# A change to a kernel

A Trainium2 kernel in raw Bass. Each change is traced through the code before it is run; then its result is given, and at the end why.

## The inputs

From the reference program:

~~~python
D_MODEL = 2048
BATCH = 1
SEQ = 256
DEPTH = 1
HEAD_DIM = 128
SB_HEADS = 6
SB_BLOCK = 128
DIL_GROUPS = ((128, 1), (512, 4), (2048, 16))
DIL_HEADS_PER_GROUP = 2
DIL_HEADS = DIL_HEADS_PER_GROUP * len(DIL_GROUPS)
GLA_HEADS = 4
GLA_DK = 128
GLA_DV = 256
GLA_GATE_RANK = 16
GLA_GATE_TAU = 16.0
GLA_CHUNK = 64
N_BRANCH = 3
D_FF = -(-8 * D_MODEL // (3 * 256)) * 256
N_MOD = 6
EPS = 1e-6
SB_W = SB_HEADS * HEAD_DIM
DIL_W = DIL_HEADS * HEAD_DIM
DIL_OUT_W = DIL_HEADS_PER_GROUP * HEAD_DIM
GLA_QK_W = GLA_HEADS * GLA_DK
GLA_V_W = GLA_HEADS * GLA_DV
IN_SPLITS = (SB_W, SB_W, SB_W, DIL_W, DIL_W, DIL_W, GLA_QK_W, GLA_QK_W, GLA_V_W, GLA_V_W, GLA_GATE_RANK, N_BRANCH * D_MODEL)
IN_WIDTH = sum(IN_SPLITS)
D_MIX = D_MODEL
ATT_HEADS = (D_MIX // 2) // HEAD_DIM
D_ATT = ATT_HEADS * HEAD_DIM
D_RNN = D_MIX - D_ATT
RNN_BLOCKS = 8
RNN_BLOCK = D_RNN // RNN_BLOCKS
CONV_WIDTH = 4
LRU_C = 8.0
Q_BLOCK = 128
COL_Q = 0
COL_K = COL_Q + D_ATT
COL_V = COL_K + D_ATT
def setup_inputs(seed=0):
    out = dict(first_inputs(seed))
    for name, value in second_inputs(seed + 1).items():
        if name != "x":
            out[name + "_2"] = value
    return out
def setup_inputs(seed=0):
    import zlib
    import numpy as np
    out = dict(_drawn_inputs(seed))
    spreads = {}
    factors = {'norm2_gain': 3.123,
     'sb_q_gain': 8.0,
     'sb_k_gain': 8.0,
     'dil_q_gain': 8.0,
     'dil_k_gain': 8.0,
     'b_gla_a': 8.0,
     'gla_out_gain': 8.0,
     'q_norm_2': 6.019,
     'k_norm_2': 8.0,
     'b_rec_gate_2': 8.0,
     'b_in_gate_2': 7.652,
     'ffn_norm_2': 3.129,
     'ple_norm_2': 8.0}
    for name, (base, spread) in spreads.items():
        noise = np.random.default_rng([zlib.crc32(name.encode()), seed]).standard_normal(out[name].shape)
        drawn = base * np.exp(spread * noise) if base else spread * noise
        out[name] = __import__('jax').numpy.asarray(drawn.astype(out[name].dtype))
    for name, factor in factors.items():
        out[name] = (out[name] * factor).astype(out[name].dtype)
    return out
~~~

## The kernel

This version passes the check below. Parts that the changes do not touch are left out, as marked.

~~~python
import concourse.bass as bass
from concourse import mybir
from contextlib import ExitStack
import numpy as np
F32 = mybir.dt.float32
F32R = mybir.dt.float32r
I32 = mybir.dt.int32
ACT = mybir.ActivationFunctionType
ALU = mybir.AluOpType
AX = mybir.AxisListType
P = 128
D = 2048
TB = 2
DC = D // P
COLS = 512
# ... lines 16 to 32 left out
PROJ2_QKV, F_COLS = 3072, 8
PROJ2 = 5120
V_BADA, V_N1, V_N2, V_MIX, V_PLE, V_CB, V_BR, V_BI, V_LAM, V_CW = 0, 96, 112, 128, 144, 160, 168, 176, 184, 192
V_SBQ, V_SBK, V_DQ, V_DK, V_FQ, V_FK, V_GG, V_C = 224, 225, 226, 227, 228, 229, 230, 232
# ... lines 37 to 43 stand in the diff
def shape_constants():
    c = np.zeros((P, C_ALL), np.float32)
    i = np.arange(P)[:, None]
    j = np.arange(P)[None, :]
    c[:, C_ID:C_ID + P] = i == j
    c[:, C_U:C_U + P] = np.where(i >= j, 1.0, 0.0)
    c[:, C_STRICT:C_STRICT + P] = i < j
    c[:, C_STRICTNEG:C_STRICTNEG + P] = np.where(i < j, 0.0, BIG_NEG)
    c[:, C_CAUSNEG:C_CAUSNEG + P] = np.where(j <= i, 0.0, BIG_NEG)
# ... lines 53 to 61 left out
    for slot in range(2):
        for g in range(3):
            head = g * 2 + slot
            slope = np.float32(2.0 ** (-8.0 * (head + 1) / n_heads))
            dil = DILATION[g]
            def bias(t, s):
                d = t - s
                ok = (d >= 0) & (d % dil == 0) & (d // dil <= 128)
                return np.where(ok, -slope * d, BIG_NEG)
            at = C_DIL + (slot * 3 + g) * 384
            c[:, at:at + 128] = bias(i, j)
# ... lines 73 to 82 stand in the diff
def program(nc, I, out):
    ctx = ExitStack()
    with ctx:
        def sb(name, shape, dt=F32):
            return ctx.enter_context(nc.sbuf_tensor(name, shape, dt))
        sems = {}
        def S(name):
            if name not in sems:
                sems[name] = ctx.enter_context(nc.semaphore(name))
            return sems[name]
        raw = sb("raw", [P, 8, 2, COLS])
        whi = sb("whi", [P, 4, 2, COLS], F32R)
        wlo = sb("wlo", [P, 4, 2, COLS], F32R)
        ahi = sb("ahi", [P, DC, TB * P], F32R)
        alo = sb("alo", [P, DC, TB * P], F32R)
# ... lines 98 to 101 left out
        big = sb("big", [P, TB * PROJ1])
# ... lines 103 to 105 left out
        def over_big(name, at, shape):
            return nc.alloc_sbuf_tensor_at(name, shape, F32R, offset=big_at + 4 * at)
# ... lines 108 to 111 left out
        gain_ffn2 = sb("gain_ffn2", [P, DC])
# ... lines 113 to 119 left out
        bank = [ctx.enter_context(nc.psum_tensor(f"bank{i}", [P, COLS], F32)) for i in range(8)]
        xf = xres[:].rearrange("p b n -> p (b n)")
        def region(base, off, n):
            return base[:, off:off + n]
# ... lines 124 to 127 left out
        tile_used = S("tile_used")
        evac_act = S("evac_act")
        evac_dve = S("evac_dve")
# ... lines 131 to 133 left out
        T_ADA = 24 * 8
# ... lines 135 to 146 left out
            def step(self, ins):
                ins.then_inc(self.sem, 1)
                self.n += 1
                self.eng.wait_ge(self.sem, self.n)
# ... lines 151 to 160 left out
        t_moe = t_out2 + 4 * 8
        t_ple = t_moe + 4 * 12 * 8
# ... lines 163 to 167 left out
        n_moe = n_out2 + 4
        n_ple = n_moe + 48
        def drive(eng, groups, tiles, tile, events=None, follow=None, prologue=True, ahead=4, single=False):
            events = events or {}
            if prologue:
                for k in range(ahead):
                    tile(k, 0, 0)
            def body(g, par, last):
                for k in range(ahead, tiles + ahead):
                    if k < tiles:
                        tile(k, g, par)
                    elif not last:
                        tile(k - tiles, g + 1, 1 - par)
                    elif follow:
                        follow(k - tiles)
                    if k in events:
                        events[k](g, par)
            if single:
                with eng.Fori(0, groups - 1) as i:
                    body(i, 0, False)
                body(groups - 1, 0, True)
                return
            pairs = (groups - 1) // 2
            if pairs > 0:
                with eng.Fori(0, pairs) as i:
                    body(i * 2, 0, False)
                    body(i * 2 + 1, 1, False)
            for g in range(2 * pairs, groups):
                body(g, g % 2, g == groups - 1)
# ... lines 197 to 215 left out
        br_v = [nat(I["w_br_sb"]), nat(I["w_br_dil"]), nat(I["w_br_gla"])]
        BR_TILES = (3, 1, 4)
        ffn_in_v = I["w_ffn_in"].rearrange("(k p) (h n) -> p k h n", p=P, h=2)
        ffn_out_v = nat(I["w_ffn_out"])
# ... lines 220 to 228 stand in the diff
        def _(sp):
            def slot_free(t, r):
                if isinstance(r, int):
                    if t + 8 * r >= 8:
# ... lines 233 to 247 left out
            for tile_no, at, name, k in rows:
                sp.dma_start(vrows[at:at + k, tile_no * P:(tile_no + 1) * P], r1(name, k)).then_inc(S("small_landed"), 16)
            sp.dma_start(vrows[96:128, P:2 * P], I["conv_w_2"].rearrange("w (k p) -> (w k) p", p=P))\
              .then_inc(S("small_landed"), 16)
            sp.dma_start(gain_ffn2[:], I["ffn_norm_2"].rearrange("(p k) -> p k", k=DC)).then_inc(S("small_landed"), 16)
# ... lines 253 to 278 left out
            def ffn_in_tile(t, s, part, r=0):
                slot_free(t, r)
                for half, sem in ((0, landed), (1, landed_up)):
                    sp.dma_start(raw[:, t % 8, :, half * HID:(half + 1) * HID],
                                 ffn_in_v[:, 2 * s:2 * s + 2, half, bass.ds(part * HID, HID)]).then_inc(sem[t % 8], 16)
# ... lines 284 to 308 left out
            sp.wait_ge(moe_dve, DVE_ORDER)
            base = [sp.value_load(first_expert[0:1, r:r + 1], min_val=0, max_val=24) for r in range(4)]
# ... lines 311 to 328 left out
            for g in range(4):
                sp.wait_ge(evac_dve, 2 + n_ple + 2 * g + 2)
# ... lines 331 to 336 left out
        proj2 = big[:, 0:TB * PROJ2].rearrange("p (b n) -> p b n", b=TB)
        T2 = TB * PROJ2
        side1 = region(big, 3072, DC * 16).rearrange("p (k n) -> p k n", k=DC)
        side2 = region(big, 3072, DC * 8).rearrange("p (k n) -> p k n", k=DC)
# ... lines 341 to 354 stand in the diff
                                                            T2 + 4736, T2 + 4864)
        side_t = {1: region(xf, 1280, 256), 2: region(big, T2, 256), 3: region(big, 5376, 256)}
        R_RXP, R_W = T2, T2 + 2080
        @block.gpsimd
        def _(pool):
# ... lines 360 to 366 left out
            for j in range(2):
                at = C_DIL + j * 3 * 384
# ... lines 369 to 396 left out
        junk = region(big, N_JUNK, D)
        xn = region(big, N_XN, TB * D).rearrange("p (b n) -> p b n", b=TB)
        htmp = region(big, 14336, 4 * TB * P).rearrange("p (r n) -> p r n", r=4)
        gate_bc = {"g1": region(big, 12288, D), "g2": region(big, 4096, D)}
        gate_dg = region(big, 8192, D)
        ysum = region(big, 0, TB * D).rearrange("p (b n) -> p b n", b=TB)
        gsig = region(big, TB * D, 3 * TB * COLS).rearrange("p (i b n) -> p i b n", i=3, b=TB)
        ymul = region(big, TB * D + 3 * TB * COLS, TB * COLS).rearrange("p (b n) -> p b n", b=TB)
# ... lines 405 to 411 stand in the diff
            "y": dict(no=1, src=ysum, gain=None, bias=None, norm=False),
            "n2": dict(no=2, stats=1, src=xres, gain=geff, bias=modt[:, 48:64], norm=True),
            "n3": dict(no=3, stats=2, src=xres, gain=vec[:, V_MIX:V_MIX + 16], bias=None, norm=True),
# ... lines 415 to 421 stand in the diff
                return proj1, h * DH, 768 + h * DH, 1536 + h * DH
            if kind == "dil":
                return proj1, 2304 + h * DH, 3072 + h * DH, 3840 + h * DH
# ... lines 425 to 487 left out
        def _(pe):
            mm = nc.tensor.matmul
            def products(t, r, parts, banks, first, last, slot=None, toks=(slice(0, P), slice(P, 2 * P))):
# ... lines 491 to 499 left out
                ins.then_inc(tile_used, 1)
            def group_free(n):
                pe.wait_ge(evac_act, n + 1)
                pe.wait_ge(evac_dve, n + 1)
# ... lines 504 to 522 left out
            def gate_broadcast(key):
                pe.wait_ge(S("gate_gd"), DC * GATE_NO[key])
# ... lines 525 to 711 left out
            for h in range(GLA_HEADS):
                pe.wait_ge(S("gl_qkm"), h + 1)
                for c in range(4):
                    b, rows = c // 2, slice(64 * (c % 2), 64 * (c % 2) + 64)
                    tok = slice(c * 64, (c + 1) * 64)
# ... lines 717 to 721 left out
            for c in range(4):
                b, rows = c // 2, slice(64 * (c % 2), 64 * (c % 2) + 64)
                tok = slice(c * 64, (c + 1) * 64)
# ... lines 725 to 745 left out
            plan, base = [], 0
# ... lines 747 to 752 left out
            def branch_tile(k, g, par):
# ... lines 754 to 757 left out
                if first:
                    pe.wait_ge(evac_act, g * 6 + (n_branch + j))
                    pe.wait_ge(evac_dve, g * 6 + (n_branch + j))
# ... lines 761 to 774 left out
            def hidden_rounds(t0, n0, parts, rnd, prefix, q0, first=None):
# ... lines 776 to 780 left out
                def turn(g, par):
                    pe.wait_ge(evac_dve, rnd * 12 + g + (n0 + 3))
# ... lines 783 to 856 left out
            one = group_one
            pe.wait_ge(S("table_landed"), 16)
            pe.wait_ge(moe_dve, DVE_ONE)
            C = bank[0]
            mm(C[:, 0:4], ones[:, 0:P], one[:, 0], start=True, stop=False)
            mm(C[:, 0:4], ones[:, 0:P], one[:, 1], start=False, stop=True)
            mm(C[:, 4:8], strict_tri, one[:, 0], start=True, stop=True)
# ... lines 864 to 907 stand in the diff
                        group_free(n0 + g)
                    products(t0 + k, g, [(xhi, xlo, 2 * k), (xhi, xlo, 2 * k + 1)], (2 * par, 2 * par + 1),
                             k == 0, k == 7, toks=x_toks)
                def turn(g, par):
                    pe.wait_ge(evac_dve, g + (n0 + 3))
                    for c in range(2):
                        for b in range(nb):
                            ins = nc.tensor.transpose(bank[4][:, c * 256 + b * P:c * 256 + (b + 1) * P],
                                                      hid[:, b, c * P:(c + 1) * P], ident[:])
                    ins.then_inc(S("hidT"), 1)
                def down_tile(i):
                    g, k = divmod(i, 8)
                    if k == 0:
                        group_free(n0 + 8 + g)
                    if i == 7:
# ... lines 923 to 942 stand in the diff
            for k in range(2):
                for b in range(TB):
                    ins = nc.tensor.transpose(bank[3][:, k * 256 + b * P:k * 256 + (b + 1) * P],
# ... lines 946 to 959 left out
        def _(act):
            A = nc.scalar.activation
            chain = Chain(act, "act_chain")
            def split_item(t, r, u, ru):
                act.wait_ge(landed[t % 8], r * 16 + 16 * (t // 8 + 1))
                act.wait_ge(tile_used, ru * 8 + (u + 1))
                A(whi[:, u % 4], raw[:, t % 8], ACT.Copy).then_inc(hi_ready, 1)
            def split_hi(t, r, up=False):
                act.wait_ge(landed[t % 8], r * 16 + 16 * (t // 8 + 1))
                if up is not False:
                    act.wait_ge(landed_up[t % 8], up)
                act.wait_ge(tile_used, r * 8 + (t - T_ADA + 1))
                A(whi[:, t % 4], raw[:, t % 8], ACT.Copy).then_inc(hi_ready, 1)
            def split_moe(t, r):
                act.wait_ge(landed[t % 8 - t % 2], r * 16 + 16 * (t // 8 + 1))
                act.wait_ge(landed[t % 8 - t % 2 + 1], r * 16 + 16 * (t // 8 + 1))
                act.wait_ge(tile_used, r * 8 + (t - T_ADA + 1))
                A(whi[:, t % 4].rearrange("p k (h n) -> p k h n", h=2),
                  pair_tile(t), ACT.Copy).then_inc(hi_ready, 1)
            def gemm_split(t0):
                return lambda k, g, par: split_hi(t0 + k, g)
            def side_hi(src, n, name, count):
                act.wait_ge(S(name), count)
                A(side_parts(n)[0], src, ACT.Copy).then_inc(S("side_hi"), 1)
# ... lines 984 to 1011 left out
            def gate_broadcast(key):
                for q in range(4):
                    act.wait_ge(S("gate_gb"), 4 * (GATE_NO[key] - 1) + q + 1)
                    A(gate_bc[key][:, q * COLS:(q + 1) * COLS], bank[6 + q % 2][:], ACT.Copy).then_inc(S("gate_bc"), 1)
            def side_turn(no, n):
                act.wait_ge(S("side_mm"), no)
                A(side_t[no][0:n, :], bank[6][0:n, 0:256], ACT.Copy).then_inc(S("side_t"), 1)
                act.wait_ge(S("side_done"), no)
# ... lines 1020 to 1026 left out
            def attention(kind):
                a = ATT[kind]
                U, per = a["units"], a["per"]
                for n in range(U * per + 2):
                    w = finished_unit(n, per, 1)
                    if w is not None:
                        for i in range(per):
# ... lines 1034 to 1037 left out
                            A(a["pt"][:, m % 2], bank[4 + m % 2][:, 0:384], ACT.Copy).then_inc(S(att(kind) + "_pt"), 1)
# ... lines 1039 to 1046 left out
                    if w is not None:
                        act.wait_ge(S(att(kind) + "_O"), HEAD0[kind] + per * (w + 1))
                        A(bhi[:, a["dst"] + w, :], bank[6 + w % 2][:, 0:256], ACT.Copy).then_inc(S(att(kind) + "_ohi"), 1)
# ... lines 1050 to 1055 left out
            def proj_evac(proj, t0):
                def ev(g, par):
                    act.wait_ge(tile_used, g * 8 + (t0 - T_ADA + 8 + 4))
                    A(proj[:, 0, bass.ds(g * COLS, COLS)], bank[2 * par][:], ACT.Copy).then_inc(evac_act, 1)
# ... lines 1060 to 1064 left out
            def proj1_evac(half):
                def ev(g, par):
                    act.wait_ge(tile_used, g * 16 + (8 * half + 8 + 4))
                    A(proj1[:, 0, bass.ds(g * (2 * COLS) + half * COLS, COLS)], bank[2 * half][:], ACT.Copy)\
                        .then_inc(evac_act, 1)
# ... lines 1070 to 1080 left out
            drive(act, 7, 24, proj1_split, {item(11): proj1_evac(0), 27: proj1_evac(1)},
                  proj1_last, prologue=False)
# ... lines 1083 to 1127 left out
            for h in range(GLA_HEADS):
# ... lines 1129 to 1135 left out
                A(E[:, :, 2], C[:, :, 1], ACT.Exp, scale=-1.0).then_inc(S("gl_ex"), 2)
            for c in range(4):
                b, rows = c // 2, slice(64 * (c % 2), 64 * (c % 2) + 64)
                for h in range(GLA_HEADS):
                    act.wait_ge(S("gl_o"), 4 * c + h + 1)
                    A(gl_og[rows, b, h * DV:(h + 1) * DV], bank[h][rows, 0:DV], ACT.Copy).then_inc(S("gl_og"), 1)
# ... lines 1142 to 1156 left out
            def gate_evac(i):
                end = (8, 19, 28)[i]
                def ev(g, par):
                    act.wait_ge(tile_used, g * 32 + (u_branch + end + 4))
                    n = 2 * i
                    act.wait_ge(evac_dve, g * 6 + (n_branch + n - 2))
                    A(gsig[:, i, 0], bank[2 * (n % 3)][:], ACT.Sigmoid)
                    A(gsig[:, i, 1], bank[2 * (n % 3) + 1][:], ACT.Sigmoid).then_inc(evac_act, 1)
                return ev
            def branch_seen(i):
                end = (11, 20, 32)[i]
                def ev(g, par):
                    act.wait_ge(evac_dve, g * 6 + (n_branch + 2 * i + 4))
                    act.sem_inc(evac_act, 1)
# ... lines 1171 to 1176 left out
            def skip_evac(n0):
                def ev(g, par):
                    act.wait_ge(evac_dve, g + (n0 + 3))
                    act.sem_inc(evac_act, 1)
# ... lines 1181 to 1185 left out
            def hidden_rounds(t0, n0, parts, rnd, prefix, q0, up0, follow):
                def up_split(k, g, par):
                    split_hi(t0 + k, rnd * 12 + g, rnd * 128 + g * 16 + (up0 + 16))
                def silu_evac(g, par):
                    act.wait_ge(tile_used, rnd * 96 + g * 8 + (t0 - T_ADA + 8 + 4))
                    for b in range(TB):
                        ins = A(silu_g[:, b], bank[2 * par + b][:, 0:HID], ACT.Silu)
                    ins.then_inc(evac_act, 1)
                def hidden_hi(g, par):
# ... lines 1195 to 1197 left out
                def down(i):
                    split_hi(t0 + 8 * parts + i, rnd * 12)
                def seen(g):
                    act.wait_ge(evac_dve, rnd * 12 + (n0 + parts + g + 3))
                    act.sem_inc(evac_act, 1)
# ... lines 1203 to 1217 left out
            drive(act, 10, 8, gemm_split(t_proj2), {11: proj_evac(proj2, t_proj2)}, lambda k: split_hi(t_out2 + k, 0),
                  prologue=False)
# ... lines 1220 to 1227 left out
            for q in range(4):
                A(big[0:1, F_CROW + q * 512:F_CROW + (q + 1) * 512], bank[q][0:1, :], ACT.Copy).then_inc(S("fox_crow"), 1)
# ... lines 1230 to 1233 left out
            A(stat[:, 16:24], stat[:, 16:24], ACT.Exp, scale=-1.0).then_inc(S("rnn_elam"), 1)
            def rnn_copy(n):
                act.wait_ge(S("rnn_T"), n + 1)
                dst = r_xp[:, n, 3:259] if n < RNN_CHUNKS else r_rg[:, n - RNN_CHUNKS]
                A(dst, bank[n % 4][:, 0:256], ACT.Copy).then_inc(S("rnn_copied"), 1)
# ... lines 1239 to 1248 left out
            for k in range(RNN_CHUNKS):
                A(r_m[k // 4][:, k % 4], r_r[:, k], ACT.Tanh, scale=r_k8[:, k:k + 1]).then_inc(S("rnn_tanh"), 1)
            act.wait_ge(S("rnn_g3"), 1)
            A(r_g, r_g, ACT.Tanh, scale=0.7978845608028654).then_inc(S("rnn_gt"), 1)
            act.wait_ge(S("rnn_xc"), 8)
            for k in range(RNN_CHUNKS):
                A(r_a[:, k], r_r[:, k], ACT.Exp, scale=r_nk8[:, k:k + 1]).then_inc(S("rnn_a"), 1)
            for i, H in enumerate(RNN_HALVES):
                act.wait_ge(S("rnn_m"), i + 1)
                A(r_m[i], r_m[i], ACT.Sqrt).then_inc(S("rnn_sqrt"), 1)
            for i, H in enumerate(RNN_HALVES):
                act.wait_ge(S("rnn_out"), i + 1)
                A(bhi[:, 8 + 4 * i:12 + 4 * i, :], r_g[:, H], ACT.Copy).then_inc(S("rnn_hi"), 1)
            drive(act, 4, 8, gemm_split(t_out2), {11: skip_evac(n_out2)}, prologue=False)
# ... lines 1263 to 1294 stand in the diff
                    act.wait_ge(tile_used, g * 8 + (t0 - T_ADA + 8 + 4))
                    for b in range(nb):
                        ins = A(silu_g[:, b], bank[2 * par + b][:, 0:HID], ACT.Silu)
                    ins.then_inc(evac_act, 1)
                def hidden_hi(g, par):
                    act.wait_ge(S("hidT"), g + (FFN_PARTS + 8 * rnd + 1))
                    A(bhi[:, bass.ds(g * 2, 2), 0:nb * P],
# ... lines 1302 to 1318 stand in the diff
            act.wait_ge(S("p_T"), 1)
            A(bhi[:, 0:2, :], bank[3][:].rearrange("p (c n) -> p c n", c=2), ACT.Copy).then_inc(S("p_hi"), 1)
            for i in range(4, 4 * 9 + 4):
                if i < 36:
                    split_hi(t_ple + i, 0)
                if i >= 10 and (i - 10) % 9 == 0 and (i - 10) // 9 < 4:
                    g = (i - 10) // 9
                    act.wait_ge(tile_used, t_ple - T_ADA + 9 * g + 8 + 4)
                    if g >= 1:
                        act.wait_ge(evac_dve, 2 + n_ple + 2 * g)
                    A(gsig[:, 0, 0], bank[0][:], ACT.Sigmoid)
                    A(gsig[:, 0, 1], bank[1][:], ACT.Sigmoid).then_inc(evac_act, 1)
                if i >= 12 and (i - 12) % 9 == 0 and (i - 12) // 9 < 4:
                    g = (i - 12) // 9
                    act.wait_ge(evac_dve, 2 + n_ple + 2 * g + 2)
                    act.sem_inc(evac_act, 1)
        @block.vector
        def _(dve):
# ... lines 1337 to 1339 left out
            def split_lo(t, r):
                dve.wait_ge(hi_ready, r * 8 + (t - T_ADA + 1))
                V.tensor_tensor(wlo[:, t % 4], raw[:, t % 8], whi[:, t % 4].bitcast(F32), ALU.subtract)\
                    .then_inc(lo_ready, 1)
# ... lines 1344 to 1347 left out
            def split_moe(t, r):
                dve.wait_ge(hi_ready, r * 8 + (t - T_ADA + 1))
                as_tile = lambda x: x.rearrange("p k (h n) -> p k h n", h=2)
                V.tensor_tensor(as_tile(wlo[:, t % 4]), pair_tile(t),
                                as_tile(whi[:, t % 4].bitcast(F32)), ALU.subtract).then_inc(lo_ready, 1)
            def side_lo(src, n, no):
                dve.wait_ge(S("side_hi"), no)
                shi, slo = side_parts(n)
                V.tensor_tensor(slo, src, shi.bitcast(F32), ALU.subtract).then_inc(S("side_lo"), 1)
            def norm_rows(key):
                cfg = NORMS[key]
                dve.wait_ge(S("norm_ss"), 2 * cfg["stats"] + 2)
                V.tensor_scalar(stat[:, 2:4], stat[:, 0:2], 1.0 / D, EPS, ALU.mult, ALU.add).then_inc(S("norm_var"), 1)
# ... lines 1361 to 1363 left out
                    V.tensor_scalar(xn[:, b], cfg["src"][:, b], stat[:, 6 + b:7 + b], None, ALU.mult)\
# ... lines 1365 to 1381 left out
            def qk_norm(kind, groups, sq, heads, gq, gk):
                at = 0
# ... lines 1384 to 1396 left out
                at = 0
# ... lines 1398 to 1418 left out
            def attention(kind, gq, gk):
# ... lines 1420 to 1422 left out
                for n in range(U * per + 3):
# ... lines 1424 to 1440 left out
                    if u is not None and u < U:
                        L, j = a["logit"][:, u % 2], (u % 2) * 2
                        dve.wait_ge(S(att(kind) + "_log"), HEAD0[kind] + (u + 1) * per)
                        V.tensor_reduce(stat[:, 4:5], L[:, :, 0:P], AX.XY, ALU.max).then_inc(S(att(kind) + "_mx"), 1)
# ... lines 1445 to 1486 left out
            def ada_store(n, src):
                dve.wait_ge(S("ada_cols"), n + 1)
                cols = bass.ds(n * 4, 4)
# ... lines 1490 to 1531 left out
            drive(dve, 7, 24, proj1_split, {item(11): proj1_evac(0),
                                            27: lambda g, par: (proj1_evac(1)(g, par),
                                                                ada_store(g + ADA_FIRST, bank[6 + par]))},
                  proj1_last, prologue=False)
# ... lines 1536 to 1658 left out
            for half in range(2):
                at = (32, 51)[half]
# ... lines 1661 to 1666 left out
            def residual_add(banks, cols, gate, n_after, chained):
                for b in range(TB):
                    if gate is not None:
                        V.tensor_tensor(prod[:, b], gate_bc[gate][:, cols], bank[banks[b]][:], ALU.mult)\
                            .then_inc(S("prod_step") if b == 0 else evac_dve, 1)
                    else:
                        o = xres[:, b, cols]
                        V.tensor_tensor(o, o, bank[banks[b]][:], ALU.add)\
                            .then_inc(S("prod_step") if b == 0 else evac_dve, 1)
                if gate is not None:
                    dve.wait_ge(evac_dve, n_after)
                    for b in range(TB):
                        o = xres[:, b, cols]
                        V.tensor_tensor(o, o, prod[:, b], ALU.add).then_inc(S("prod_step"), 1)
# ... lines 1681 to 1691 left out
            def hidden_rounds(t0, n0, parts, rnd, prefix, q0, gate, follow):
                def up_split(k, g, par):
                    split_lo(t0 + k, rnd * 12 + g)
                def hid_evac(g, par):
# ... lines 1696 to 1700 left out
                def hidden_lo(g, par):
# ... lines 1702 to 1705 left out
                def down(i):
# ... lines 1707 to 1725 left out
            drive(dve, 10, 8, gemm_split(t_proj2), {11: proj_evac(proj2, t_proj2)}, lambda k: split_lo(t_out2 + k, 0),
                  prologue=False)
# ... lines 1728 to 1734 left out
            dve.sem_inc(S("qk_scaled"), 1)
# ... lines 1736 to 1764 left out
            dve.sem_inc(S("rnn_k8"), 1)
# ... lines 1766 to 1787 left out
            for i, H in enumerate(RNN_HALVES):
                dve.wait_ge(S("rnn_hi"), i + 1)
                at = slice(8 + 4 * i, 12 + 4 * i)
# ... lines 1791 to 1796 left out
            for b in range(TB):
                dve.wait_ge(moe_act, ACT_XN + b)
                V.tensor_tensor(xn_lo[:, b], xn[:, b], xn_hi[:, b].bitcast(F32), ALU.subtract).then_inc(moe_dve, 1)
            dve.wait_ge(S("table_landed"), 16)
            dve.wait_ge(S("side_done"), 3)
            def by_block(at, n):
                return rt[:, at:at + TB * n].rearrange("p (b n) -> p b n", b=TB)
            def wide(v, n):
                return v.rearrange("p (b a) -> p b a", a=1).to_broadcast([P, TB, n])
            def both(v, n):
                return v.rearrange("p (a n) -> p a n", a=1).to_broadcast([P, TB, n])
# ... lines 1808 to 1812 left out
            V.tensor_tensor(ex, lg[:, :, 0:4], wide(gmax, 4), ALU.subtract).then_inc(S("rt_sub"), 1)
# ... lines 1814 to 1817 left out
            for b in range(TB):
                V.tensor_scalar(group_one[:, b], tab(M_G, 4), at4[:, b:b + 1], None, ALU.is_equal)\
                    .then_inc(moe_dve, 1)
            dve.wait_ge(moe_dve, DVE_ONE)
# ... lines 1822 to 1826 left out
            count, here = rt[:, 304:308], rt[:, 308:316].rearrange("p (b n) -> p b n", b=TB)
            dve.wait_ge(moe_pe, PE_COUNT)
# ... lines 1829 to 1833 left out
            step(V.tensor_reduce(large, tie, AX.X, ALU.min))
            step(V.tensor_scalar(large, large, 16.0, None, ALU.add))
            past, order = rt[:, 332:336], rt[:, 336:340]
            step(V.tensor_scalar(past, tab(M_REST, 4), large, None, ALU.is_ge))
            step(V.scalar_tensor_tensor(order, past, 8.0, tab(M_REST8, 4), ALU.mult, ALU.add))
            step(V.tensor_scalar(order[:, 0:1], large, 16.0, 8.0, ALU.add, ALU.mult))
            V.tensor_copy(first_expert[:], order).then_inc(moe_dve, 1)
            after, small, base = rt[:, 340:344], rt[:, 344:348], rt[:, 348:352]
# ... lines 1842 to 1850 stand in the diff
                V.tensor_scalar(slot_is[:, b], tab(M_IOTA, SLOTS), slot[:, b:b + 1], None, ALU.is_equal)\
                    .then_inc(moe_dve, 1)
            m1, m2 = rt[:, 24:26], rt[:, 26:28]
            eq1, eq2, rest = by_block(256, 8), by_block(272, 8), by_block(288, 8)
            def first_of(eq, values, best, at):
                step(V.tensor_reduce(best, values, AX.X, ALU.max))
                step(V.tensor_tensor(eq, values, wide(best, 8), ALU.is_equal))
                step(V.scalar_tensor_tensor(eq, eq, -64.0, both(tab(M_I8, 8), 8), ALU.mult, ALU.add))
                step(V.tensor_reduce(at, eq, AX.X, ALU.min))
# ... lines 1860 to 1864 left out
            V.tensor_tensor(rt[:, 40:42], m2, m1, ALU.subtract).then_inc(S("rt_dif"), 1)
            dve.wait_ge(S("rt_exp"), 2)
            gw, w1, w2 = rt[:, 28:30], rt[:, 30:32], rt[:, 32:34]
            step(V.reduce_sum(gw, ex, AX.X))
            step(V.reciprocal(gw, gw))
            step(V.tensor_scalar(w1, rt[:, 40:42], 1.0, None, ALU.add))
            step(V.reciprocal(w1, w1))
            step(V.tensor_tensor(w1, w1, gw, ALU.mult))
# ... lines 1873 to 1914 stand in the diff
                    V.tensor_tensor(blo[:, bass.ds(g * 2, 2), 0:nb * P],
                                    bank[4][:].rearrange("p (c n) -> p c n", c=2)[:, :, 0:nb * P],
                                    bhi[:, bass.ds(g * 2, 2), 0:nb * P].bitcast(F32), ALU.subtract)\
# ... lines 1918 to 1937 stand in the diff
            norm("n5")
            dve.wait_ge(S("p_hi"), 1)
            V.tensor_tensor(blo[:, 0:2, :], bank[3][:].rearrange("p (c n) -> p c n", c=2),
                            bhi[:, 0:2, :].bitcast(F32), ALU.subtract).then_inc(S("p_lo"), 1)
            for i in range(4, 4 * 9 + 4):
                if i < 36:
                    split_lo(t_ple + i, 0)
                if i >= 10 and (i - 10) % 9 == 0 and (i - 10) // 9 < 4:
                    g = (i - 10) // 9
                    dve.wait_ge(evac_act, 2 + n_ple + 2 * g + 1)
                    dve.sem_inc(evac_dve, 1)
                if i >= 12 and (i - 12) % 9 == 0 and (i - 12) // 9 < 4:
                    g = (i - 12) // 9
                    dve.wait_ge(tile_used, t_ple - T_ADA + 9 * g + 9 + 4)
# ... lines 1952 to 1954 left out
                    for b in range(TB):
                        o = xres[:, b, g * COLS:(g + 1) * COLS]
                        V.tensor_tensor(o, o, prod[:, b], ALU.add)\
                            .then_inc(S("ple_sum") if b == 0 else evac_dve, 1)
# ... lines 1959 to 1980 left out
~~~

## The check

Each version is built for the chip and then run in the instruction-level simulator with its race detector on. The run must end, and the outputs must be finite and agree with the reference within bounds. A version can fail by a data race, a semaphore race, a deadlock, NaN or inf, wrong values, a read of memory that it has not written, or a refusal by the build. The simulator fills memory that was never written with NaN and refuses most reads of bytes that still belong to an earlier tile.

## Change 1, to the kernel above

~~~diff
--- before.py
+++ after.py
@@ -37,7 +37,7 @@
 V_ALL = 248
 C_ID, C_U, C_STRICT, C_STRICTNEG, C_CAUSNEG, C_TRI, C_R, C_GMASK, C_DIL = 0, 128, 256, 384, 512, 640, 768, 1152, 1216
 C_MOE = C_DIL + 2 * 3 * 384
-SLOTS = 5 * P
+SLOTS = 3 * P
 M_STRICT, M_IOTA, M_I8, M_G, M_BASE, M_REST, M_REST8 = 0, P, P + SLOTS, P + SLOTS + 8, P + SLOTS + 12, P + SLOTS + 16, P + SLOTS + 20
 M_ALL = P + SLOTS + 24
 C_ALL = C_MOE + M_ALL
@@ -73,10 +73,10 @@
             c[:, at + 128:at + 384] = bias(i + 128, np.arange(256)[None, :])
     m = c[:, C_MOE:]
     m[:, M_STRICT:M_STRICT + P] = i < j
-    m[:, M_IOTA:M_IOTA + SLOTS] = np.arange(SLOTS)
+    m[:, M_IOTA:M_IOTA + SLOTS] = np.arange(SLOTS) + 1
     m[:, M_I8:M_I8 + 8] = np.arange(8) - 64
     m[:, M_G:M_G + 4] = np.arange(4) - 16
-    m[:, M_BASE:M_BASE + 4] = 2 * P + P * np.arange(4)
+    m[:, M_BASE:M_BASE + 4] = P * np.arange(4) + 1
     m[:, M_REST:M_REST + 4] = np.arange(-1, 3) - 16
     m[:, M_REST8:M_REST8 + 4] = 8 * np.arange(-1, 3)
     return c
@@ -220,9 +220,9 @@
         eg_v = I["w_expert_gate_2"].rearrange("e (p k) n -> p e k n", k=DC)
         eu_v = I["w_expert_up_2"].rearrange("e (p k) n -> p e k n", k=DC)
         ed_v = I["w_expert_down_2"].rearrange("e (k p) n -> p e k n", p=P)
-        PE_COUNT, PE_TOKENS, PE_WSLOT, PE_GATHER = 1, 2, 7, 8
-        ACT_XN, ACT_TOKENS, ACT_GATHER = 1, 3, 6
-        DVE_XN, DVE_ONE, DVE_ORDER, DVE_SLOT, DVE_W8, DVE_TOKENS, DVE_WSLOT, DVE_GATHER = 1, 4, 5, 7, 8, 9, 11, 12
+        PE_COUNT, PE_GATHER, PE_TOKENS = 1, 2, 18
+        ACT_XN, ACT_GATHER, ACT_TOKENS = 1, 3, 19
+        DVE_XN, DVE_ONE, DVE_ORDER, DVE_SLOT, DVE_W8, DVE_GATHER, DVE_WSLOT = 1, 4, 5, 7, 8, 9, 25
         moe_pe, moe_act, moe_dve = S("moe_pe"), S("moe_act"), S("moe_dve")
         block = ctx.enter_context(nc.Block())
         @block.sync
@@ -341,14 +341,14 @@
         route = region(big, 2048, DC * 36).rearrange("p (k n) -> p k n", k=DC)
         flat = lambda t: t[:].rearrange("p a b n -> p (a b n)")
         table = region(big, 1024, M_ALL)
-        slot_is = flat(wlo)[:, 0:TB * SLOTS].rearrange("p (b n) -> p b n", b=TB)
+        slot_is = over_big("slot_is", 2304, [P, TB, SLOTS])
         route_parts = [flat(t)[:, 2048:2048 + DC * 36].rearrange("p (k n) -> p k n", k=DC) for t in (whi, wlo)]
-        token_of = over_big("token_of", 1024, [P, 5, TB * P])
-        w8 = region(big, 2304, 16).rearrange("p (b n) -> p b n", b=TB)
-        wslot = region(big, 2320, 40).rearrange("p (j n) -> p j n", j=5)
+        token_of = over_big("token_of", 1024, [P, 3, TB * P])
+        w8, wlarge = (region(big, at, 16).rearrange("p (b n) -> p b n", b=TB) for at in (1792, 1808))
+        wslot = region(big, 1824, 24).rearrange("p (j n) -> p j n", j=3)
         ghi, glo = over_big("ghi", 3072, [P, DC, 384]), over_big("glo", 9216, [P, DC, 384])
         xn_hi, xn_lo = (t[:].rearrange("p (b k) n -> p b (k n)", b=TB) for t in (bhi, blo))
-        y_hi, y_lo = (t[:, 0:4, :].rearrange("p (j k) n -> p j (k n)", j=2) for t in (ahi, alo))
+        y_hi, y_lo = (t[:, 0:2, :].rearrange("p k n -> p (k n)") for t in (ahi, alo))
         dil_mask = [proj1[:, j, 0:3 * 384].rearrange("p (h n) -> p h n", h=3) for j in range(2)]
         G_R, G_MASK, G_W, G_B, G_AT, G_OG = 0, 384, 448, 960, 1472, 1728
         F_QKT, F_L, F_PT, F_CROW, F_NEGROW, F_CAUS, F_U = (T2, T2 + 1024, T2 + 1792, T2 + 2560, T2 + 4608,
@@ -405,7 +405,7 @@
         silu_g = region(big, 0, TB * HID).rearrange("p (b n) -> p b n", b=TB)
         hid = region(big, 512, TB * HID).rearrange("p (b n) -> p b n", b=TB)
         prod = region(big, 1024, TB * COLS).rearrange("p (b n) -> p b n", b=TB)
-        rt = region(big, 4352, 1024)
+        rt = region(big, 0, 512)
         GATE_NO = {"g1": 1, "g2": 2, "n1": 1, "n2": 2}
         NORMS = {
             "n1": dict(no=0, stats=0, src=xres, gain=geff, bias=modt[:, 0:16], norm=True),
@@ -415,7 +415,6 @@
             "n4": dict(no=4, stats=3, src=xres, gain=gain_ffn2[:], bias=None, norm=True, strided=True),
             "n5": dict(no=5, stats=4, src=xres, gain=vec[:, V_PLE:V_PLE + 16], bias=None, norm=True),
         }
-        MOE_BLOCKS = ((0, 1), (2,), (3,), (4,))
         group_one = rt[:, 148:156].rearrange("p (b n) -> p b n", b=TB)
         def att_cols(kind, h):
             if kind == "sb":
@@ -864,44 +863,39 @@
             mm(C[:, 8:12], strict_tri, one[:, 1], start=True, stop=False)
             mm(C[:, 8:12], ones[:, 0:P], one[:, 0], start=False, stop=True).then_inc(moe_pe, 1)
             pe.wait_ge(moe_dve, DVE_SLOT)
-            for j in range(5):
+            for k in range(DC):
+                if k >= 8:
+                    pe.wait_ge(moe_dve, DVE_GATHER + k - 8)
+                for n, (src, b) in enumerate(((xn_hi, 0), (xn_lo, 0), (xn_hi, 1), (xn_lo, 1))):
+                    ins = mm(bank[k % 8][:, 0:SLOTS], src[:, b, k:D:DC], slot_is[:, b], start=(n == 0), stop=(n == 3))
+                ins.then_inc(moe_pe, 1)
+            pe.wait_ge(moe_dve, DVE_GATHER + 11)
+            for j in range(3):
                 for b in range(TB):
-                    ins = nc.tensor.transpose(bank[3 + j][:, b * P:(b + 1) * P],
+                    at = (j % 2) * 256 + b * P
+                    ins = nc.tensor.transpose(bank[2 + j // 2][:, at:at + P],
                                               slot_is[:, b, j * P:(j + 1) * P].bitcast(F32), ident[:])
-                ins.then_inc(moe_pe, 1)
-            pe.wait_ge(moe_dve, DVE_W8)
-            for j in range(5):
+                if j < 2:
+                    ins.then_inc(moe_pe, 1)
+            for j in range(3):
                 for b in range(TB):
-                    ins = mm(bank[2][:, j * 8:(j + 1) * 8], slot_is[:, b, j * P:(j + 1) * P].bitcast(F32), w8[:, b],
-                             start=(b == 0), stop=(b == TB - 1))
+                    ins = mm(bank[3][:, 256 + j * 8:256 + (j + 1) * 8], slot_is[:, b, j * P:(j + 1) * P].bitcast(F32),
+                             w8[:, b], start=(b == 0), stop=(b == TB - 1))
             ins.then_inc(moe_pe, 1)
-            for k in range(DC):
-                if k == 1:
-                    pe.wait_ge(moe_dve, DVE_WSLOT)
-                    pe.wait_ge(moe_act, ACT_TOKENS + 2)
-                if k >= 4:
-                    pe.wait_ge(moe_dve, DVE_GATHER + k - 4)
-                for cols, at in ((slice(2 * P, SLOTS), bank[2 * (k % 4)][:, 0:384]),
-                                 (slice(0, 2 * P), bank[2 * (k % 4) + 1][:, 0:256])):
-                    for n, (src, b) in enumerate(((xn_hi, 0), (xn_lo, 0), (xn_hi, 1), (xn_lo, 1))):
-                        ins = mm(at, src[:, b, k:D:DC], slot_is[:, b, cols], start=(n == 0), stop=(n == 3))
-                ins.then_inc(moe_pe, 1)
-            def moe_scatter(rnd, g, blocks):
-                n = 4 * rnd + g
+            def moe_scatter(rnd, g):
+                n = 4 * (rnd - 1) + g
                 pe.wait_ge(evac_dve, n_moe + 12 * rnd + 8 + g + 3)
                 if n >= 1:
                     pe.wait_ge(S("moe_added"), n)
                 for b in range(TB):
-                    o = bank[5 + b][:]
-                    for i, j in enumerate(blocks):
-                        tok = token_of[:, j, b * P:(b + 1) * P]
-                        mm(o, tok, y_hi[:, i], start=(i == 0), stop=False)
-                        ins = mm(o, tok, y_lo[:, i], start=False, stop=(i == len(blocks) - 1))
+                    tok = token_of[:, rnd - 1, b * P:(b + 1) * P]
+                    mm(bank[5 + b][:], tok, y_hi, start=True, stop=False)
+                    ins = mm(bank[5 + b][:], tok, y_lo, start=False, stop=True)
                 ins.then_inc(S("moe_sc"), 1)
-            def moe_round(rnd, blocks, before):
-                t0, n0, nb = t_moe + 96 * rnd, n_moe + 12 * rnd, len(blocks)
+            def moe_round(rnd):
+                t0, n0, nb = t_moe + 96 * rnd, n_moe + 12 * rnd, TB if rnd == 0 else 1
                 xhi, xlo = (ahi, alo) if rnd == 0 else (ghi, glo)
-                x_toks = [slice(j * P, (j + 1) * P) for j in (blocks if rnd == 0 else (rnd - 1,))]
+                x_toks = [slice(j * P, (j + 1) * P) for j in ((0, 1) if rnd == 0 else (rnd - 1,))]
                 h_toks = [slice(i * P, (i + 1) * P) for i in range(nb)]
                 def up_tile(k, g, par):
                     if k == 0:
@@ -923,20 +917,21 @@
                         pe.wait_ge(S("hsplit"), FFN_PARTS + 8 * rnd + 8)
                     products(t0 + 64 + i, 0, [(bhi, blo, 2 * k), (bhi, blo, 2 * k + 1)],
                              (2 * (g % 2), 2 * (g % 2) + 1), k == 0, k == 7, toks=h_toks)
-                    if g >= 1 and k == 2:
-                        moe_scatter(rnd, g - 1, blocks)
+                    if rnd >= 1 and g >= 1 and k == 2:
+                        moe_scatter(rnd, g - 1)
                 for k in range(4):
-                    if rnd == 0:
-                        pe.wait_ge(moe_dve, DVE_GATHER + 4 * k + 3)
                     up_tile(k, 0, 0)
-                    if before and k == 1:
-                        moe_scatter(rnd - 1, 3, before)
+                    if rnd >= 2 and k == 1:
+                        moe_scatter(rnd - 1, 3)
+                if rnd == 0:
+                    pe.wait_ge(moe_act, ACT_TOKENS + 1)
+                    pe.wait_ge(moe_dve, DVE_WSLOT)
                 drive(pe, 8, 8, up_tile, {9: turn}, down_tile, prologue=False)
                 for i in range(4, 32):
                     down_tile(i)
-            for rnd, blocks in enumerate(MOE_BLOCKS):
-                moe_round(rnd, blocks, MOE_BLOCKS[rnd - 1] if rnd else None)
-            moe_scatter(3, 3, MOE_BLOCKS[3])
+            for rnd in range(4):
+                moe_round(rnd)
+            moe_scatter(3, 3)
             stage_end(pe, "pe")
             norm("n5")
             pe.wait_ge(S("p_landed"), 16)
@@ -1263,32 +1258,33 @@
             stage_end(act, "act")
             side_hi(route, 36, "route_landed", 32)
             norm("n4")
-            side_turn(3, 36)
             for b in range(TB):
                 act.wait_ge(S("norm_xn"), 2 * NORMS["n4"]["stats"] + 2)
                 A(xn_hi[:, b], xn[:, b], ACT.Copy).then_inc(moe_act, 1)
+            side_turn(3, 36)
             act.wait_ge(S("rt_sub"), 1)
             A(rt[:, 0:8], rt[:, 0:8], ACT.Exp).then_inc(S("rt_exp"), 1)
             act.wait_ge(S("rt_dif"), 1)
             A(rt[:, 40:42], rt[:, 40:42], ACT.Exp).then_inc(S("rt_exp"), 1)
-            for j in range(3):
-                act.wait_ge(moe_pe, PE_TOKENS + j)
-                A(token_of[:, j], bank[3 + j][:, 0:256], ACT.Copy).then_inc(moe_act, 1)
             for k in range(DC):
                 act.wait_ge(moe_pe, PE_GATHER + k)
-                gain = gain_ffn2[:, k:k + 1]
-                A(ghi[:, k], bank[2 * (k % 4)][:, 0:384], ACT.Identity, scale=gain)
-                A(ahi[:, k], bank[2 * (k % 4) + 1][:, 0:256], ACT.Identity, scale=gain).then_inc(moe_act, 1)
-            def moe_out_hi(rnd, g, nb):
-                n = 4 * rnd + g
+                A(ghi[:, k], bank[k % 8][:, 0:SLOTS], ACT.Identity, scale=gain_ffn2[:, k:k + 1]).then_inc(moe_act, 1)
+                if k >= 9 and k % 2 == 1:
+                    split_moe(t_moe + (k - 9) // 2, 0)
+            act.wait_ge(moe_pe, PE_TOKENS + 1)
+            for j in range(2):
+                A(token_of[:, j], bank[2][:, j * 256:(j + 1) * 256], ACT.Copy).then_inc(moe_act, 1)
+            def moe_out_hi(rnd, g):
+                n = 4 * (rnd - 1) + g
                 act.wait_ge(tile_used, t_moe - T_ADA + 96 * rnd + 64 + 8 * (g + 1) + 4)
                 if n >= 1:
                     act.wait_ge(S("moe_sc"), n)
-                for i in range(nb):
-                    ins = A(y_hi[:, i], bank[2 * (g % 2) + i][:], ACT.Copy)
-                ins.then_inc(evac_act, 1)
-            def moe_round(rnd, nb, follow):
-                t0 = t_moe + 96 * rnd
+                A(y_hi, bank[2 * (g % 2)][:], ACT.Copy).then_inc(evac_act, 1)
+            def moe_seen(g):
+                act.wait_ge(evac_dve, n_moe + 8 + g + 3)
+                act.sem_inc(evac_act, 1)
+            def moe_round(rnd, follow):
+                t0, nb = t_moe + 96 * rnd, TB if rnd == 0 else 1
                 def up_split(k, g, par):
                     split_moe(t0 + k, g)
                 def silu_evac(g, par):
@@ -1302,17 +1298,19 @@
                       bank[4][:].rearrange("p (c n) -> p c n", c=2)[:, :, 0:nb * P], ACT.Copy).then_inc(S("hhi"), 1)
                 def down(i):
                     split_hi(t0 + 64 + i, 0)
-                drive(act, 8, 8, up_split, {10: silu_evac, 11: hidden_hi}, down, prologue=(rnd == 0))
+                drive(act, 8, 8, up_split, {10: silu_evac, 11: hidden_hi}, down, prologue=False)
                 for i in range(4, 36):
                     if i < 32:
                         down(i)
                     else:
                         follow(i - 32)
                     if i % 8 == 3 and i > 8:
-                        moe_out_hi(rnd, i // 8 - 1, nb)
-            for rnd, blocks in enumerate(MOE_BLOCKS):
-                moe_round(rnd, len(blocks),
-                          (lambda k: split_hi(t_ple + k, 0)) if rnd == 3 else
+                        if rnd == 0:
+                            moe_seen(i // 8 - 1)
+                        else:
+                            moe_out_hi(rnd, i // 8 - 1)
+            for rnd in range(4):
+                moe_round(rnd, (lambda k: split_hi(t_ple + k, 0)) if rnd == 3 else
                           (lambda k: split_moe(t_moe + 96 * (rnd + 1) + k, 0)))
             stage_end(act, "act")
             norm("n5")
@@ -1842,9 +1840,9 @@
             step(V.tensor_scalar(after, tab(M_G, 4), large, None, ALU.is_gt))
             step(V.tensor_scalar(small, tab(M_G, 4), large, None, ALU.not_equal))
             step(V.scalar_tensor_tensor(base, after, -128.0, tab(M_BASE, 4), ALU.mult, ALU.add))
-            step(V.tensor_tensor(base, base, small, ALU.mult))
             step(V.tensor_tensor(here, here, both(base, 4), ALU.add))
             step(V.tensor_tensor(here, here, group_one, ALU.mult))
+            step(V.tensor_tensor(here, here, both(small, 4), ALU.mult))
             slot = rt[:, 352:354]
             step(V.tensor_reduce(slot, here, AX.X, ALU.add))
             for b in range(TB):
@@ -1873,42 +1871,44 @@
             step(V.tensor_tensor(w2, w1, rt[:, 40:42], ALU.mult))
             step(V.tensor_tensor(eq1, eq1, wide(w1, 8), ALU.mult))
             step(V.tensor_tensor(eq2, eq2, wide(w2, 8), ALU.mult))
-            V.tensor_tensor(w8, eq1, eq2, ALU.add).then_inc(moe_dve, 1)
-            for j in range(3, 5):
-                dve.wait_ge(moe_pe, PE_TOKENS + j)
-                V.tensor_copy(token_of[:, j], bank[3 + j][:, 0:256]).then_inc(moe_dve, 1)
-            dve.wait_ge(moe_pe, PE_WSLOT)
-            V.tensor_copy(wslot, bank[2][:, 0:40].rearrange("p (j n) -> p j n", j=5)).then_inc(moe_dve, 1)
+            step(V.tensor_tensor(w8, eq1, eq2, ALU.add))
+            hit, in_large = by_block(360, 4), rt[:, 368:370]
+            step(V.tensor_tensor(hit, group_one, both(small, 4), ALU.mult))
+            step(V.tensor_reduce(in_large, hit, AX.X, ALU.add))
+            step(V.tensor_scalar(in_large, in_large, -1.0, 1.0, ALU.mult, ALU.add))
+            V.tensor_tensor(wlarge, w8, wide(in_large, 8), ALU.mult).then_inc(moe_dve, 1)
             for k in range(DC):
                 dve.wait_ge(moe_act, ACT_GATHER + k)
-                gain = gain_ffn2[:, k:k + 1]
-                V.scalar_tensor_tensor(glo[:, k], bank[2 * (k % 4)][:, 0:384], gain, ghi[:, k].bitcast(F32),
-                                       ALU.mult, ALU.subtract)
-                V.scalar_tensor_tensor(alo[:, k], bank[2 * (k % 4) + 1][:, 0:256], gain, ahi[:, k].bitcast(F32),
+                V.scalar_tensor_tensor(glo[:, k], bank[k % 8][:, 0:SLOTS], gain_ffn2[:, k:k + 1], ghi[:, k].bitcast(F32),
                                        ALU.mult, ALU.subtract).then_inc(moe_dve, 1)
-            def moe_out_lo(rnd, g, nb):
-                n = 4 * rnd + g
+                if k >= 9 and k % 2 == 1:
+                    split_moe(t_moe + (k - 9) // 2, 0)
+            dve.wait_ge(moe_pe, PE_TOKENS + 2)
+            V.tensor_copy(token_of[:, 2], bank[3][:, 0:256])
+            V.tensor_copy(wslot, bank[3][:, 256:280].rearrange("p (j n) -> p j n", j=3)).then_inc(moe_dve, 1)
+            def moe_out_lo(rnd, g):
+                n = 4 * (rnd - 1) + g
                 dve.wait_ge(evac_act, n_moe + 12 * rnd + 8 + g + 3)
                 if n >= 1:
                     dve.wait_ge(S("moe_sc"), n)
-                for i in range(nb):
-                    ins = V.tensor_tensor(y_lo[:, i], bank[2 * (g % 2) + i][:], y_hi[:, i].bitcast(F32), ALU.subtract)
-                ins.then_inc(evac_dve, 1)
+                V.tensor_tensor(y_lo, bank[2 * (g % 2)][:], y_hi.bitcast(F32), ALU.subtract).then_inc(evac_dve, 1)
             def moe_add(rnd, g):
-                dve.wait_ge(S("moe_sc"), 4 * rnd + g + 1)
+                dve.wait_ge(S("moe_sc"), 4 * (rnd - 1) + g + 1)
                 for b in range(TB):
                     o = xres[:, b, g * COLS:(g + 1) * COLS]
                     ins = V.tensor_tensor(o, o, bank[5 + b][:], ALU.add)
                 ins.then_inc(S("moe_added"), 1)
-            def moe_round(rnd, blocks, follow):
-                t0, n0, nb = t_moe + 96 * rnd, n_moe + 12 * rnd, len(blocks)
+            def moe_round(rnd, follow):
+                t0, n0 = t_moe + 96 * rnd, n_moe + 12 * rnd
+                weights = [wlarge[:, 0], wlarge[:, 1]] if rnd == 0 else [wslot[:, rnd - 1]]
+                nb = len(weights)
                 def up_split(k, g, par):
                     split_moe(t0 + k, g)
                 def hid_evac(g, par):
                     dve.wait_ge(evac_act, g + (n0 + 3))
-                    for i, j in enumerate(blocks):
+                    for i, w in enumerate(weights):
                         ins = V.scalar_tensor_tensor(hid[:, i], bank[2 * par + i][:, HID:2 * HID],
-                                                     wslot[:, j, bass.ds(g, 1)], silu_g[:, i], ALU.mult, ALU.mult)
+                                                     w[:, bass.ds(g, 1)], silu_g[:, i], ALU.mult, ALU.mult)
                     ins.then_inc(evac_dve, 1)
                 def hidden_lo(g, par):
                     dve.wait_ge(S("hhi"), g + (FFN_PARTS + 8 * rnd + 1))
@@ -1918,20 +1918,25 @@
                         .then_inc(S("hsplit"), 1)
                 def down(i):
                     split_lo(t0 + 64 + i, 0)
-                if rnd > 0:
+                if rnd >= 2:
                     moe_add(rnd - 1, 3)
-                drive(dve, 8, 8, up_split, {10: hid_evac, 11: hidden_lo}, down, prologue=(rnd == 0))
+                drive(dve, 8, 8, up_split, {10: hid_evac, 11: hidden_lo}, down, prologue=False)
                 for i in range(4, 36):
                     if i < 32:
                         down(i)
                     else:
                         follow(i - 32)
                     if i % 8 == 3 and i > 8:
-                        moe_out_lo(rnd, i // 8 - 1, nb)
-                    if i % 8 == 6 and i > 8:
+                        g = i // 8 - 1
+                        if rnd == 0:
+                            dve.wait_ge(tile_used, t0 - T_ADA + 64 + 8 * (g + 1) + 4)
+                            residual_add((2 * (g % 2), 2 * (g % 2) + 1), slice(g * COLS, (g + 1) * COLS), None, 0, False)
+                        else:
+                            moe_out_lo(rnd, g)
+                    if rnd >= 1 and i % 8 == 6 and i > 8:
                         moe_add(rnd, i // 8 - 1)
-            for rnd, blocks in enumerate(MOE_BLOCKS):
-                moe_round(rnd, blocks, (lambda k: split_lo(t_ple + k, 0)) if rnd == 3 else
+            for rnd in range(4):
+                moe_round(rnd, (lambda k: split_lo(t_ple + k, 0)) if rnd == 3 else
                           (lambda k: split_moe(t_moe + 96 * (rnd + 1) + k, 0)))
             moe_add(3, 3)
             stage_end(dve, "dve")
~~~

### Trace

1. Hunks in order.
   - Constants: `SLOTS` goes from 640 to 384, `M_IOTA` starts at 1, `M_BASE` is 128g+1.
   - Semaphore numbers: `PE_*`, `ACT_*` and `DVE_*` are renumbered on `moe_pe`, `moe_act`, `moe_dve`.
   - Placement: `slot_is` leaves `wlo` for `big` 2304; `token_of` has 3 blocks; `w8`, `wlarge`, `wslot` sit at 1792, 1808, 1824; `y_hi`/`y_lo` lose a block; `rt` goes to 0..512.
   - PE: the gather comes first and uses one bank per k; then transposes into banks 2 and 3 and weights into bank 3; the scatter runs only in rounds 1 to 3.
   - ACT: `xn_hi` precedes `side_turn(3)`; expert splits sit inside the gather; `moe_seen` serves round 0.
   - DVE: `here` is masked by `small`; `wlarge` is new; round 0 ends in `residual_add`.

2. Slot arithmetic. For group g other than the large one, `base` is 128g+1, less 128 when g is past the large group, so it is 128·rank+1. Adding the strict count gives 1..128, 129..256, 257..384. `here` times `group_one` times `small` leaves 0 for a token of the large group, and the iota runs 1..384, so 0 matches nothing. Can a small group exceed 128 of the 256 tokens? The large group has the greatest count, so a second one has at most 128. The ranks match `order`: entry 0 is `(large+16)*8`, and entries 1..3 skip the large group. This closes.

3. Weights. `hit` is 1 in a small group; `in_large` becomes 1 minus its sum, hence 1 only for the large group. `wlarge = w8 * in_large` zeroes the other tokens, so dense round 0 adds nothing to them. `by_block(360, 4)` is 360..367 and `in_large` is 368..369, above `slot` at 352..353 and inside 512.

4. Space in `big`, in floats: `rt` 0..511, table 1024..1559 (`M_ALL` = 536), `token_of` 1024..1791, `w8` 1792..1807, `wlarge` 1808..1823, `wslot` 1824..1847, `route` 2048..2623, `slot_is` 2304..3071, `ghi` 3072..9215, `glo` 9216..15359.
   - `slot_is` over `route`: `route` is read to make the side parts; DVE waits `side_done` 3 before routing and writes `slot_is` long afterwards.
   - `token_of` over the table: ACT writes blocks 0 and 1 after `moe_pe` 19 and DVE writes block 2 after 20, both of which follow PE's wait for `DVE_GATHER + 11`. That DVE work follows every `tab(...)` read, `M_I8` included.
   - `side_t[3]` at 5376 lies in `ghi`: the first `ghi` write follows `DVE_SLOT`, behind `side_done` 3.
   - `silu_g` 0..511 covers `rt`: round 0's first silu waits for tile 7, and PE issues tiles 4 and up only after `moe_dve` 25, past all `rt` reads.
   - `prod` 1024..2047 covers the weights and `token_of`: does round 0 write it? `residual_add(..., None, 0, False)` takes the branch adding directly to `xres`. Closed.

5. `moe_dve` by hand: `xn_lo` 1, 2; `group_one` 3, 4; `first_expert` 5; `slot_is` 6, 7; `wlarge` 8; gathers 9..24; `wslot` 25. `moe_act`: `xn_hi` 1, 2; gathers 3..18; tokens 19, 20. `moe_pe`: counts 1; gathers 2..17; transposes j=0 at 18, j=1 at 19; j=2 gives none and the weight products give 20. ACT waits 19, DVE waits `PE_TOKENS + 2` = 20, PE waits 20 and 25. All agree.

6. Gather banks. k=0 writes bank 0, whose counts DVE reads before slot production. k=8 reuses bank 0 after 9, which is glo 0, itself after ghi 0. k=15 waits 16, glo 7. Transposes into banks 2 and 3 follow value 20, glo 11; the last users of those banks are k=10 and k=11. ACT and DVE may then be in banks 4 to 7 only. ACT reads bank 2 after 19 while PE writes bank 3: different banks. The PSUM page of the Trainium skill says `first_mm` clears the bank's written bits and not its data; the transposed columns 0..255 of bank 3 are complete, and each j pair finishes before the next starts, so nothing is lost.

7. Could a router logit still lie in bank 1 or 2 when the gather starts? Old PE waited `DVE_W8` before touching banks 0, 1, 2; new PE waits only for `DVE_SLOT`. `lg` is defined in lines left out, as are the side transposes. The printed side product is in bank 6 and `bank[0]` holds the counts; no printed line puts logits in bank 1 or 2. This remains a small open risk.

8. Early splits. ACT and DVE call `split_moe` at k = 9, 11, 13, 15 for tiles 0, 1, 2, 3, replacing the prologue; `drive(..., prologue=False)` starts at 4. They overwrite `whi`/`wlo` slots, but `slot_is` is no longer there, and the side parts were consumed before `side_done` 3. Could this stall the gather? PE at k=15 needs only glo 7, so a split waiting on weights at k=9 cannot hold it. The weights depend on `DVE_ORDER` = 5, already given.

9. Round 0 operands. `ahi`/`alo` are no longer overwritten by a gather; they hold the output of `norm("n4")`, used by the router. Feature order: n4 is `strided=True`, the gather uses `k:D:DC`, the gain is `"(p k) -> p k"` and the experts are `"e (p k) n"`, all the same. Both token slices 0..127 and 128..255 exist.

10. PE entry to round 0: tiles 0..3 use banks 0 and 1, free since glo 9. Banks 2, 3 and 4 are used only from `drive` on, after 20 and 25 were waited for.

11. Evacuation counts. Eight hidden groups bring both counters to n_moe+10. Down g=0: DVE waits for its eighth tile, then `residual_add` increments `evac_dve` once (b=1) to n_moe+11; ACT's `moe_seen(0)` waits n_moe+11 and increments. g=3 gives n_moe+14 on both. PE at down g=2 needs n_moe+11, exactly the g=0 release. Round 1 group 0 needs n_moe+13, group 1 needs n_moe+14. A round still adds 12. The extra `prod_step` increments meet no printed wait.

12. Scatter. First is (1,0): n=0, waits `evac_dve` n_moe+23, the count after `moe_out_lo(1, 0)`. Banks 5 and 6 were freed by glo 13 and 14. Middle (1,3): issued in round 2 after up tile 1, n=3, needs `moe_added` 3. DVE sits in `moe_add(1, 3)` waiting `moe_sc` 4; tiles 0..3 of round 2 were split by `follow`, so no cycle. Last (3,3): n=11, `moe_added` 11; `moe_add(3, 3)` waits 12. `y_hi` over `ahi` is first written in round 1 after all round 0 tiles are used.

13. `xres` in round 1: `moe_add(1, g)` follows a scatter that needed a later `evac_dve` than round 0's adds, so the read after write is ordered through PE. `wlarge` and `wslot` are likewise behind 25 and `tile_used`.

14. `xn_hi` before `side_turn(3)`: `bhi` was last read by the output projection, and both precede a `norm_xn` wait behind the stage end. The side product reads `ahi`, not `bhi`. No new wait closes a cycle.

15. No certain fault is found. The riskiest new access is the gather using banks 1 and 2 after `DVE_SLOT` alone; for the printed accesses it closes by `pe.wait_ge(moe_dve, DVE_SLOT)` at the start and `DVE_GATHER + k - 8` on reuse. Counts, places and values agree, so a pass is expected, with the unseen home of the logits and unseen `prod_step` users as the residue.

Verdict before the run: it passes the check (chance of passing: 85 in 100).

### Result

The version passed the check.

## Why change 1 passed

A near version failed with a data race:

~~~text
PsumBankConflict: PSUM bank conflict (core 0): Activation READ(bank2) and the earlier PE WRITE(bank2) both use PSUM bank 2, partitions 0-31, and nothing orders them: the earlier instruction is PE instruction #8905 and engine Activation is only synchronized with PE instructions through #8903.
Prior Instruction I-9309 :  PE Matmult out=[dt.float32@bank2_set+384:[[512, 128], [1, 128]]] in=[dt.float32@ident_set:[[128, 128], [1, 128]], dt.float32@slot_is_2160_set+512:[[768, 128], [1, 128]]] start_tensor_calc=True stop_tensor_calc=True is_transpose=True tile_size=(128, 128) tile_position=(0, 0)  update:S[moe_pe]++1
[cut]
~~~

From that version to this one:

~~~diff
--- before.py
+++ after.py
@@ -1272,6 +1272,6 @@
                 if k >= 9 and k % 2 == 1:
                     split_moe(t_moe + (k - 9) // 2, 0)
+            act.wait_ge(moe_pe, PE_TOKENS + 1)
             for j in range(2):
-                act.wait_ge(moe_pe, PE_TOKENS + j)
                 A(token_of[:, j], bank[2][:, j * 256:(j + 1) * 256], ACT.Copy).then_inc(moe_act, 1)
             def moe_out_hi(rnd, g):
~~~

The place most easily broken is bank 2, which holds two transposed token blocks. PE writes `bank[2 + j // 2]` at `(j % 2) * 256 + b * P`: j=0 fills columns 0..255, j=1 fills 256..511, and each ends in a `moe_pe` increment (18, then 19). ACT copies both blocks out. `act.wait_ge(moe_pe, PE_TOKENS + 1)` before the loop holds the first copy until 19, when PE has finished with bank 2. The j=2 transposes and the weight products go to bank 3, which these two ACT copies do not read.

The near version waited `PE_TOKENS + j` inside the loop, so the first copy could start at 18. Its message names the PE write `bank2_set+384`, which is j=1, b=1, the transpose that increments `moe_pe`, and says ACT is synchronized with PE only through #8903, before #8905. The message names an ACT read of bank 2, but the line of that instruction is cut; it is likely the j=0 copy of columns 0..255, disjoint from the columns written. The rule is in the message and in the Trainium skill's PSUM page: a bank and 32-partition quadrant shared by two engines must be ordered, whatever the columns. The page measures such overlaps on trn2 as `PSUM_COLLISION`. The near version on a chip: not run.

The trace in hindsight. The forecast was right. Step 6 decided it: "ACT reads bank 2 after 19 while PE writes bank 3". Recounted, `PE_TOKENS + 1` is 19 and j=2 goes to `bank[3]`.

Step 14 is false in "both precede a norm_xn wait": the `xn_hi` copy follows `act.wait_ge(S("norm_xn"), ...)` and `side_turn(3, 36)` stands after that loop.

Step 7 rested on left-out lines for the logits, step 14 for the side product's operands, step 11 for `prod_step`. The simulator's pass settles those doubts for the simulator only.

Step 15 ranked the gather's banks 1 and 2 as the riskiest access; the near version broke at the token copies that step 6 had closed.

To carry over. When several results are packed into one PSUM bank and another engine copies them out, check that the reader's first wait covers the last write into that bank and quadrant, or that the writer waits for the copy before it writes there again; a wait for only the write of the columns it reads is not enough.
